# A change to a kernel

A Trainium2 kernel in raw Bass. Each change is traced through the code before it is run; then its result is given, and at the end why.

## The inputs

From the reference program:

~~~python
D_MODEL = 2048
BATCH = 1
SEQ = 256
DEPTH = 1
HEAD_DIM = 128
N_HEADS_A = 8
N_HEADS_B = 8
D_A = N_HEADS_A * HEAD_DIM
D_B = N_HEADS_B * HEAD_DIM
D_MIX = D_A + D_B
IDX_HEADS = 16
IDX_DIM = 64
DSA_TOPK_MAX = 256
MOBA_BLOCK = 256
MOBA_TOPK_MAX = 3
DSA_Q_CHUNK = 64
MOBA_Q_CHUNK = 16
RMS_EPS = 1e-6
NEG_INF = -1e30
COL_WIDTHS = [D_A, D_A, D_A, D_A,
              IDX_HEADS * IDX_DIM, IDX_DIM, IDX_HEADS,
              D_B, D_B, D_B, D_B]
D_IN = sum(COL_WIDTHS)
COL_SPLITS = [int(s) for s in np.cumsum(COL_WIDTHS)[:-1]]
D_MIX_2 = D_MODEL
RWKV_HEAD = 64
RWKV_WIDTH = D_MIX_2 // 2
RWKV_HEADS = RWKV_WIDTH // RWKV_HEAD
DECAY_LORA = 64
AAA_LORA = 64
GATE_LORA = 160
GN_EPS = 64e-5
QK_NOPE = 128
QK_ROPE = 64
V_HEAD = 128
MLA_WIDTH = D_MIX_2 - RWKV_WIDTH
MLA_HEADS = MLA_WIDTH // V_HEAD
Q_LORA = 512
KV_LORA = 512
ROPE_THETA = 10000.0
Q_BLOCK = 128
D_FF = 5632
CONV_W = 3
NORM_EPS = 1e-6
NEG_INF_2 = -1e30
D_IN_2 = sum(IN_SPLITS)
def setup_inputs(seed=0):
    out = dict(first_inputs(seed))
    for name, value in second_inputs(seed + 1).items():
        if name != "x":
            out[name + "_2"] = value
    return out
def setup_inputs(seed=0):
    import zlib
    import numpy as np
    out = dict(_drawn_inputs(seed))
    spreads = {}
    factors = {'b_ada': 5.589,
     'g_norm': 4.218,
     'q_norm_a': 8.0,
     'k_norm_a': 8.0,
     'k_norm_idx': 5.782,
     'q_norm_b': 8.0,
     'k_norm_b': 8.0,
     'rwkv_w2_2': 64.0,
     'rwkv_k_k_2': 27.481,
     'rwkv_gn_w_2': 16.184,
     'rwkv_gn_b_2': 45.61,
     'mla_q_norm_g_2': 8.0,
     'mla_kv_norm_g_2': 5.574,
     'ffn_conv_b_2': 27.61,
     'rwkv_k_a_2': 5.085,
     'rwkv_r_k_2': 3.729,
     'ffn_norm_g_2': 7.636}
    for name, (base, spread) in spreads.items():
        noise = np.random.default_rng([zlib.crc32(name.encode()), seed]).standard_normal(out[name].shape)
        drawn = base * np.exp(spread * noise) if base else spread * noise
        out[name] = jnp.asarray(drawn.astype(out[name].dtype))
    for name, factor in factors.items():
        out[name] = (out[name] * factor).astype(out[name].dtype)
    return out
~~~

## The kernel

This version passes the check below. Parts that the changes do not touch are left out, as marked.

~~~python
from contextlib import ExitStack
import numpy as np
import concourse.bass as bass
from concourse import mybir
F32 = mybir.dt.float32
F32R = mybir.dt.float32r
I32 = mybir.dt.int32
ALU = mybir.AluOpType
ACT = mybir.ActivationFunctionType
AX_X = mybir.AxisListType.X
ds = bass.ds
P = 128
L = 256
TT = L // P
D = 2048
KT = D // P
DH = 128
HEADS = 8
D_A = HEADS * DH
# ... lines 20 to 26 left out
SPAN = P + L
NSLOT = 4
PK = 4
PIECES = KT // PK
CH = 512
# ... lines 32 to 42 left out
MLA_W = HEADS * (DH + ROPE)
# ... lines 44 to 83 left out
class Steps:
    def __init__(self, sem, names):
        self.sem, self.names, self.at = sem, names, 0
    def mark(self, ins, name):
        assert self.names[self.at % len(self.names)] == name, (self.names[self.at % len(self.names)], name)
        self.at += 1
        ins.then_inc(self.sem, 1)
    def wait(self, eng, name, step):
        eng.wait_ge(self.sem, step * len(self.names) + (self.names.index(name) + 1))
def build(nc, a, out):
    ctx = ExitStack()
    with ctx:
        def sb(name, *shape, dt=F32):
            return ctx.enter_context(nc.sbuf_tensor(name, [P, *shape], dt))
        def sem(name):
            return ctx.enter_context(nc.semaphore(name))
        BANK = [ctx.enter_context(nc.psum_tensor(f"bank{i}", [P, 512], F32)) for i in range(8)]
        base = (nc.sbuf_base + 31) // 32 * 32
        ctx.enter_context(nc.sbuf_tensor("slab", [P, 52944], F32))
        def sb(name, off, *shape, dt=F32):
            return nc.alloc_sbuf_tensor_at(name, [P, *shape], dt, offset=base + 4 * off)
        X = sb("X", 0, TT, D)
        WR = sb("WR", 4096, NSLOT, PK * CH)
        WL = sb("WL", 4096, NSLOT, PK * CH, dt=F32R)
# ... lines 108 to 114 stand in the diff
        level0T = sb("level0T", 25216, P)[:]
        small = sb("small", 25344, 512)
        masks = sb("masks", 25856, 1216)
        causal_dist = masks[:, 0:SPAN]
        causal_mask = masks[:, SPAN:2 * SPAN]
        bias_a = masks[:, 2 * SPAN:3 * SPAN]
        slope = sb("slope", 27072, 2 * HEADS)
        ARENA = 25600
        arena = sb("arena", 27088, ARENA)
        diag = sb("diag", 52688, TT, P)
        used = [0]
        def at(off, *shape):
            n = int(np.prod(shape))
            assert off + n <= ARENA, (off, n)
            v = arena[:, off:off + n]
            used[0] = off + n
            if len(shape) == 1:
                return v
            names = "abcd"[:len(shape)]
            return v.rearrange(f"p ({' '.join(names)}) -> p {' '.join(names)}",
                               **{m: s for m, s in zip(names[1:], shape[1:])})
        def col(name, j=0, n=1):
            g, row, _ = VEC[name]
# ... lines 138 to 156 left out
        Z1 = at(4096, 2, TT, D_A)
        QT = at(8192, 2, HEADS, L)
        KTT = at(12288, 2, HEADS, L)
        XN = [at(o, D) for o in (5120, 19968)]
        rows = at(16384, 4, P)
        stage = at(16896, 2, TT, CH)
        square = at(18944, TT, CH)
        QI = at(19968, 8, L)
        S_sb = at(16896, 2, SPAN)
        Pr = at(17664, 2, SPAN)
        PTs = at(18432, 2, SPAN)
        KI = at(22016, TT, KW)
        KIT = at(23200, L)
        KIX = at(22176, TT, 2, P)
        KB = at(22688, 2, L)
        relu = at(23200, 2, CH)
        score = at(24224, SPAN)
        work = at(24608, SPAN)
        kin_g = at(24992, IDX_DIM)
        mod_row = at(4096, CH)
        CA = at(4608, KT, 32)
        ada_w = [at(8192 + PK * CH * i, PK * CH) for i in range(4)]
        gate_sum = at(19200, CH)
# ... lines 180 to 190 stand in the diff
        SH = at(8196, 4, L)
        S2, Pr2, PT2 = at(7168, 2, SPAN), at(7936, 2, SPAN), at(8704, 2, SPAN)
        CQ = at(9472, 4, LORA)
        YM = at(9472, TT, 1024)
        KPE = at(11520, TT, ROPE)
        CT = at(11648, 8, L)
        QN = at(13696, HEADS, L)
        KN = at(15744, HEADS, L)
        VM = at(17792, TT, 1024)
        QPE = at(19840, TT, 512)
        QPR = at(20864, TT, 512)
        QPT = at(21888, 4, L)
        KPX = at(22912, TT, 2, P)
        KPT = at(23424, 2, L)
        ang = at(23936, 2, TT, 32)
        turns = at(24064, 2, TT, 32)
        inv_freq = at(24192, 32)
        rope_tmp = at(24224, 4, 256)
        pos_i = arena[:, 25248:25250].bitcast(I32)
        pos = at(25250, 2)
        XN2 = at(13696, TT, D)
        hf2 = at(17792, 2, 2, L)
        hf3 = at(20864, 2, 2, L)
        cstat = small[:, 256:260]
        crstd = small[:, 260:264]
        half1 = sb("half1", 11264, 5120)
        RA = sb("RA", 16384, 2, 8, L)
        Lw = YR
        El, KKn = RA[:, 0], RA[:, 1]
        Bv = sb("Bv", 22528, 8, L)
# ... lines 221 to 261 left out
        AH = sb("AH", 27088 + 22576, 2, PK, L, dt=F32R)
        AL = sb("AL", 27088 + 13872, 2, PK, L, dt=F32R)
# ... lines 264 to 278 left out
        xT_ready, xT_taken = sem("xT_ready"), sem("xT_taken")
# ... lines 280 to 286 left out
        probsT_ready, probsT_taken, out_ready, out_taken = map(
            sem, ["probsT_ready", "probsT_taken", "out_ready", "out_taken"])
# ... lines 289 to 291 left out
        hi_ready, lo_ready, ht_ready, a_ready, c_wide = map(
            sem, ["hi_ready", "lo_ready", "ht_ready", "a_ready", "c_wide"])
# ... lines 294 to 318 left out
        def attention_pe(pe, heads, base, qk, v, Pr, PTs, beside=lambda h: None):
# ... lines 320 to 330 left out
            for h in range(heads):
# ... lines 332 to 334 left out
                for n, c0 in enumerate((0, P, 2 * P)):
                    last = pe.transpose(BANK[2 + h % 2][:, n * P:(n + 1) * P], Pr[:, h % 2, c0:c0 + P], ident[:])
# ... lines 337 to 341 left out
                if h >= 2:
                    pe.wait_ge(out_taken, 2 * (base + h - 1))
# ... lines 344 to 349 left out
        def attention_act(act, heads, base, S_sb, Pr, PTs, beside=lambda h: None):
            def exps(h):
# ... lines 352 to 354 left out
                for t, (c0, w) in enumerate(((0, P), (P, L))):
                    act.activation(Pr[:, h % 2, c0:c0 + w], S_sb[:, h % 2, c0:c0 + w], ACT.Exp,
                                   bias=nmax[:, 2 * h + t:2 * h + t + 1],
                                   accum_out=rowsum[:, 2 * h + t:2 * h + t + 1]).then_inc(probs_ready, 1)
            def turn(h):
# ... lines 360 to 362 left out
                act.activation(PTs[:, h % 2, :], BANK[2 + h % 2][:, 0:SPAN], ACT.Copy).then_inc(probsT_taken, 1)
# ... lines 364 to 370 left out
        def attention_dve(dve, own, heads, base, bias, coef, emit, S_sb, beside=lambda h: None):
            def maxima(h):
# ... lines 373 to 375 left out
                dve.scalar_tensor_tensor(out=S_sb[:, h % 2, :], in0=bias(h), scalar=coef(h),
# ... lines 377 to 379 left out
                for t, (c0, w) in enumerate(((0, P), (P, L))):
                    dve.tensor_reduce(nmax[:, 2 * h + t:2 * h + t + 1], S_sb[:, h % 2, c0:c0 + w], AX_X, ALU.max,
                                      negate=True).then_inc(max_ready, 1)
            def finish(h):
# ... lines 384 to 386 left out
                for t in range(TT):
                    emit(h, t, BANK[6 + h % 2][:, t * DH:(t + 1) * DH],
                         rsum_inv[:, 2 * h + t:2 * h + t + 1]).then_inc(out_taken, 1)
# ... lines 390 to 404 left out
        n_wo = n_gate + KT
        n_wag = n_wo + 4 * PIECES
# ... lines 407 to 416 left out
        def whole(n):
            return n_gate <= n < n_wo or n_low <= n < n_wo2
# ... lines 419 to 445 left out
        def low_part(eng, n, s, more, ready):
            w = (s, width_of(n), tiles_of(n))
            eng.wait_ge(hi_ready, more * 2 + (2 * nth(n) + s + 1))
            eng.tensor_tensor(half(WL, n % NSLOT, *w), half(WR, n % NSLOT, *w), half(WH, nth(n) % 2, *w),
                              ALU.subtract).then_inc(ready, 1)
# ... lines 451 to 471 left out
        def _(sp):
# ... lines 473 to 533 left out
            for k in range(KT):
                ada_row(n_gate + k, k, 2 * D)
            with sp.Fori(0, 4) as i:
                chunk(n_wo, w_out, i * CH, CH, shift=i * PIECES)
# ... lines 538 to 568 left out
            for s in range(2):
                for t in range(TT):
                    sp.wait_ge(fin_ready, TT * s + t + 1)
                    o = slice(s * D // 2, (s + 1) * D // 2)
# ... lines 573 to 575 left out
        def _(pool):
# ... lines 577 to 579 left out
            own.link(pool.memset(ident[:], 0.0))
            pool.affine_select(out=ident[:], in_=ident[:], compare_op=ALU.not_equal, fill=1.0, base=0,
# ... lines 582 to 591 left out
            for h in range(2 * HEADS):
                pool.memset(slope[:, h:h + 1], float(np.float32(2.0 ** (-8.0 * (h % HEADS + 1) / HEADS)))) \
# ... lines 594 to 604 left out
            lows(n_wo, n_wag)
# ... lines 606 to 689 left out
            for g in range(4):
                k = slice(8 + 2 * g, 10 + 2 * g)
                pool.wait_ge(y_hi, g + 1)
                pool.tensor_tensor(HL[:, k, :], YMT[:, 2 * g:2 * g + 2, :], HH[:, k, :], ALU.subtract).then_inc(ht_ready, 1)
# ... lines 694 to 699 left out
        CONSTS = 1 + 4 + 2 * HEADS + 1
        @block.tensor
        def _(pe):
# ... lines 703 to 719 left out
            def tok_chunk(n, pair, width, more=0, begin=lambda kk: None, rot=0):
                for q in range(PIECES):
                    wh, wl = view(WH, nth(n + q) % 2, width), view(WL, (n + q) % NSLOT, width)
                    for k in range(PK):
                        kk = q * PK + k
                        begin(kk)
                        split(n + q, k, more)
                        for t in range(TT):
                            o = slice(t * P, (t + 1) * P)
                            last = product(BANK[2 * pair + t][:, 0:width], (HH[:, (kk + rot) % KT, o], HL[:, (kk + rot) % KT, o]),
                                           (wh[:, k, :], wl[:, k, :]), kk == 0, kk == KT - 1)
                        done(k, last)
            def feat_chunk(n, pair, width, more=0, begin=lambda kk: None, pk=PK):
                for q in range(KT // pk):
                    wh, wl = view(WH, nth(n + q) % 2, width, pk), view(WL, (n + q) % NSLOT, width, pk)
                    for k in range(pk):
                        kk = q * pk + k
                        begin(kk)
                        split(n + q, k, more, pk)
                        for f in range(width // P):
                            o = slice(f * P, (f + 1) * P)
                            last = product(BANK[2 * pair + f // 2][:, (f % 2) * L:(f % 2 + 1) * L],
                                           (wh[:, k, o], wl[:, k, o]), (HH[:, kk, :], HL[:, kk, :]),
                                           kk == 0 and f % 2 == 0, kk == KT - 1)
                        done(k, last, pk)
            def wide_chunk(n, first, width, more=0, begin=lambda kk: None):
                for q in range(PIECES):
                    wh, wl = view(WH, nth(n + q) % 2, width), view(WL, (n + q) % NSLOT, width)
                    for k in range(PK):
                        kk = q * PK + k
                        begin(kk)
                        split(n + q, k, more)
                        for f in range(width // P):
                            o = slice(f * P, (f + 1) * P)
# ... lines 754 to 756 left out
                            last = pe.matmul(bank[:, 0:L], wl[:, k, o], HX[:, 0, kk, :], start=False, stop=kk == KT - 1,
                                             skip_group_check=True)
                        done(k, last)
            def ada_piece(n, k, bank):
                arrived(n)
                for g in range(4):
                    o = slice(32 * g, 32 * g + 32)
                    last = pe.matmul(bank[o, :], CW[:, k, :], WR[:, n % NSLOT, g * CH:(g + 1) * CH], start=k == 0,
                                     stop=k == KT - 1)
                last.then_inc(piece_done, 1)
            def mod_piece(n):
# ... lines 768 to 771 left out
                for g in range(4):
                    o = slice(32 * g, 32 * g + 32)
# ... lines 774 to 782 left out
            def piece(n, q, token, first, width):
                wh, wl = view(WH, nth(n) % 2, width), view(WL, n % NSLOT, width)
                for k in range(PK):
                    kk = q * PK + k
                    if kk % 2 == 0:
                        pe.wait_ge(ht_ready, kk // 2 + 1)
                    split(n, k)
                    if token:
                        for t in range(TT):
                            o = slice(t * P, (t + 1) * P)
                            last = product(BANK[first + t][:, 0:width], (HH[:, kk, o], HL[:, kk, o]),
                                           (wh[:, k, :], wl[:, k, :]), kk == 0, kk == KT - 1)
                    else:
                        for f in range(width // P):
                            o = slice(f * P, (f + 1) * P)
                            last = product(BANK[first + f // 2][:, (f % 2) * L:(f % 2 + 1) * L],
                                           (wh[:, k, o], wl[:, k, o]), (HH[:, kk, :], HL[:, kk, :]),
                                           kk == 0 and f % 2 == 0, kk == KT - 1)
                    done(k, last)
            def to_feature(src, g, first, base, scaled=False):
                bank = BANK[first + (base + g) % 2]
                if base + g >= 2:
                    pe.wait_ge(xT_taken, 2 * (base + g - 1))
                for f in range(2):
                    for t in range(TT):
                        o = bank[:, f * L + t * P:f * L + (t + 1) * P]
                        x = src[:, t, (2 * g + f) * P:(2 * g + f + 1) * P]
                        last = (pe.matmul(o, x, diag[:, t, :], start=True, stop=True) if scaled else
                                pe.transpose(o, x, ident[:]))
                last.then_inc(xT_ready, 1)
            def all_to_feature(src, kt, first, base):
                for g in range(kt // 2):
                    to_feature(src, g, first, base)
            def taken(ht, *turn):
                def begin(kk):
                    if kk % 2 == 0:
                        if turn and kk // 2 + 2 < 8:
                            turn[0](kk // 2 + 2)
                        pe.wait_ge(ht_ready, ht + kk // 2 + 1)
                return begin
            pe.wait_ge(consts_set, 1)
            pe.wait_ge(c_in, 16)
            pe.transpose(BANK[7][:, 0:KT], c_rows[0:KT, :], ident[0:KT, 0:KT]).then_inc(cT_ready, 1)
# ... lines 826 to 829 left out
            for g, r in enumerate(GROUP_ROWS):
                last = pe.transpose(BANK[6][:, g * P:g * P + r], rows[0:r, g, :], ident[0:r, 0:r])
            last.then_inc(colsT_ready, 1)
            pe.wait_ge(xn_ready, 2)
            for g in range(8):
                to_feature(X, g, 4, 0, scaled=True)
            for n in range(4, 8):
                mod_piece(n)
            for q in range(4):
                more = 8 * (q + 1)
                mod_cols(q)
                for i, (token, first, width) in enumerate(((False, 1, P), (False, 4, CH), (False, 6, CH), (True, 2, CH))):
# ... lines 842 to 845 left out
                    if q == 3 and i == 1:
                        pe.wait_ge(kiT_taken, 1)
                        for t in range(TT):
                            last = pe.transpose(BANK[0][:, t * P:t * P + P], KIT[:, t * P:(t + 1) * P], ident[:])
# ... lines 850 to 852 left out
            for lo in range(2):
                for t in range(TT):
                    last = pe.transpose(BANK[4][:, lo * L + t * P:lo * L + (t + 1) * P], KIX[:, t, lo, :], ident[:])
# ... lines 856 to 865 left out
            def index_from(s):
                def begin(kk):
                    if kk % 2 == 1:
                        index_step(s + kk // 2)
                return begin
            for b in range(2):
                for j in range(8):
                    if b == 0 and j == 0:
                        continue
                    if b == 0 and j == 1:
                        pe.wait_ge(kb_ready, 1)
                    pe.wait_ge(act_took, b * 16 + 6 + 2 * j - 2)
                    tok_chunk(n_br + PIECES * j, (j + 1) % 2, CH, more=b * (8 * PIECES),
                              **(dict(begin=index_from(8 * (j - 5))) if b == 0 and j in (5, 6) else {}))
                    if 1 <= j <= 4:
                        c = j - 1
                        pe.wait_ge(head_normed, b * 4 + c + 1)
                        for g in range(2):
                            for f in range(2):
                                for t in range(TT):
                                    h = 2 * g + f
                                    last = pe.transpose(BANK[4 + 2 * (c % 2) + g][:, f * L + t * P:f * L + (t + 1) * P],
                                                        stage[:, c % 2, t, h * P:(h + 1) * P], ident[:])
# ... lines 889 to 918 stand in the diff
            pe.wait_ge(xn_ready, 4)
            turn_x = lambda g: to_feature(X, g, 4, 16, scaled=True)
            turn_x(0)
            turn_x(1)
            wide_chunk(n_wag, 0, 3 * P, begin=taken(16, turn_x))
            for j in range(3):
                if j == 1:
                    pe.wait_ge(xT_taken, 2 * 24)
                elif j == 2:
                    pe.wait_ge(act_took, ACT_RKV + 2)
                tok_chunk(n_c + PIECES * j, 2 + (1 + j) % 2, C_WIDTH[j])
            def rkv_chunk(i, j):
                if not isinstance(i, int):
                    pe.wait_ge(raw_taken, i * 8 + (4 * j - 1))
                elif j == 0:
                    pe.wait_ge(raw_taken, 3)
                else:
                    pe.wait_ge(act_took, ACT_RKV + 6)
                wide_chunk(n_rkv + PIECES * j, 4 * j, CH, more=i * (2 * PIECES))
            for j in range(2):
                rkv_chunk(0, j)
            with pe.Fori(1, 3) as i:
                for j in range(2):
# ... lines 942 to 947 left out
            for g in range(4):
                for f in range(2):
                    for q in range(2):
                        rows_ = slice(64 * q, 64 * q + 64)
# ... lines 952 to 964 left out
            pe.wait_ge(xT_taken, 2 * 29)
# ... lines 966 to 996 left out
            pe.wait_ge(xT_taken, 2 * 31)
# ... lines 998 to 1029 left out
            attention_pe(pe, HEADS, 2 * HEADS,
# ... lines 1031 to 1035 left out
            pe.wait_ge(out_taken, 6 * HEADS)
            all_to_feature(YM, 8, 4, 31)
            pe.wait_ge(xT_taken, 2 * 35)
# ... lines 1039 to 1041 left out
            halves = (slice(0, N), slice(N, P))
# ... lines 1043 to 1139 left out
            def y_spread():
                pe.wait_ge(y_rstd_sq, 1)
                pe.wait_ge(sel_set, 1)
                for g in range(4):
                    o = slice(32 * g, 32 * g + 32)
                    pe.matmul(BANK[g][:, :], head_sel[o, :], y_scale[o, :], start=True, stop=True).then_inc(y_sum, 1)
            def out2_piece(m, begin=lambda kk: None):
# ... lines 1147 to 1149 left out
                for k in range(PK):
                    kk = q * PK + k
                    begin(kk)
                    split(n, k)
                    for t in range(TT):
                        o = slice(t * P, (t + 1) * P)
                        last = product(BANK[(4 + 2 * c) % 8 + t][:, :], (HH[:, kk, o], HL[:, kk, o]),
                                       (wh[:, k, :], wl[:, k, :]), kk == KT // 2, kk == KT // 2 - 1)
                    done(k, last)
            def attended(kk):
                if kk % 2 == 0:
                    pe.wait_ge(ht_ready, 24 + (kk - 8) // 2 + 1)
# ... lines 1162 to 1178 left out
            turn_x = lambda g: to_feature(X, g, 4, 35, scaled=True)
# ... lines 1180 to 1186 left out
            gate_up(0, begin=taken(28, turn_x))
            with pe.Fori(1, FF // CH) as i:
                gate_up(i)
            def down(g, first, final, more=0):
                pe.wait_ge(a_ready, more + (g + 1))
                for c in range(4):
# ... lines 1193 to 1196 left out
                    for k in range(PK):
                        split(n, k, more * PIECES)
                        for t in range(TT):
                            o = slice(t * P, (t + 1) * P)
# ... lines 1201 to 1210 left out
        def _(act):
            own = Chain(act, act_chain_s)
            act.dma_start(c_rows[0:KT, :], a["c"][0].rearrange("(a n) -> a n", n=P)).then_inc(c_in, 16)
            for t in range(TT):
                act.dma_start(X[:, t, :], a["x"][0, t * P:(t + 1) * P, :]).then_inc(x_in, 16)
            def high(n, more=0, first=lambda s: None):
                for s in range(2):
                    first(s)
                    if s == 0:
                        act.wait_ge(piece_in[n % NSLOT], more * (16 // NSLOT) + 16 * (n // NSLOT + 1))
                    if nth(n) >= 2 or not isinstance(more, int):
                        if s == 0:
                            act.wait_ge(half_done, more + (nth(n) - 1))
                        else:
                            act.wait_ge(piece_done, more + (SPLIT[nth(n) - 2] + 1))
                    w = (s, width_of(n), tiles_of(n))
                    act.activation(half(WH, nth(n) % 2, *w), half(WR, n % NSLOT, *w), ACT.Copy).then_inc(hi_ready, 1)
            def rest_then_next(n, more=0, following=True, rest=True):
                for q in (2, 3, 4, 5)[0 if rest else 2:4 if following else 2]:
                    high(n + q, more)
            def sqrt_of(dst, src):
                return act.activation(dst, src, ACT.Sqrt)
            def read_chunk(n, pair, dsts, func=ACT.Copy, more=0, width=CH, parts=P):
# ... lines 1234 to 1237 left out
            act.activation(cs, BANK[7][:, 0:KT], ACT.Silu).then_inc(cs_ready, 1)
# ... lines 1239 to 1243 left out
            for g in range(8):
                act.wait_ge(xT_ready, g + 1)
                act.activation(xT[:, 2 * g:2 * g + 2, :].rearrange("p f n -> p (f n)"), BANK[4 + g % 2][:, :],
                               ACT.Copy).then_inc(xT_taken, 2)
            def take_feature(dsts, base, gains=None):
                for g in range(len(dsts) // 2):
                    act.wait_ge(xT_ready, base + g + 1)
                    for f in range(2):
                        k = 2 * g + f
                        act.activation(dsts[k], BANK[4 + (base + g) % 2][:, f * L:(f + 1) * L], ACT.Copy,
                                       scale=gains[k] if gains else 1.0).then_inc(xT_taken, 1)
            def take_split(hf, groups, base, ht, n, gains=None, biases=None):
                for g in range(groups):
                    if g == 6:
                        high(n + 2)
                    act.wait_ge(xT_ready, base + g + 1)
                    if g >= 2:
                        act.wait_ge(ht_ready, ht + g - 1)
                    for f in range(2):
                        k = 2 * g + f
                        src = BANK[4 + (base + g) % 2][:, f * L:(f + 1) * L]
                        if biases:
                            ins = act.activation(hf[:, g % 2, f, :], src, ACT.Identity, bias=biases[k], scale=gains[k])
                        else:
                            ins = act.activation(hf[:, g % 2, f, :], src, ACT.Copy, scale=gains[k] if gains else 1.0)
                        ins.then_inc(xT_taken, 1)
                high(n + 3)
            for q in range(4):
                act.wait_ge(ada_done, 8 * (q + 1))
                act.activation(mod_row, BANK[0][:, :], ACT.Copy).then_inc(row_took, 1)
                high(n_in + 4 * q)
# ... lines 1275 to 1278 left out
                high(n_in + 4 * q + 1)
                if q == 3:
                    act.wait_ge(piece_done, n_in + 13)
                    act.activation(KIT, BANK[1][:, 0:L], ACT.Copy).then_inc(kiT_taken, 1)
                high(n_in + 4 * q + 2)
                high(n_in + 4 * q + 3)
            act.wait_ge(ki_ready, 1)
            for t in range(TT):
                act.activation(KI[:, t, :], BANK[0][:, t * P:t * P + KW], ACT.Copy).then_inc(act_took, 1)
            def take_queries(j):
                act.wait_ge(piece_done, n_in + 14 + j)
                for t in range(TT):
                    act.activation(QI[:, 4 * j + 2 * t:4 * j + 2 * t + 2, :].rearrange("p a n -> p (a n)"),
                                   BANK[4 + 2 * j + t][:, :], ACT.Copy).then_inc(act_took, 1)
            take_queries(0)
            high(n_br + PIECES)
# ... lines 1295 to 1297 left out
            high(n_br + PIECES + 1)
            act.wait_ge(kixT_ready, 1)
            act.activation(KB.rearrange("p a n -> p (a n)"), BANK[4][:, :], ACT.Copy).then_inc(kb_ready, 1)
# ... lines 1301 to 1307 left out
            for b in range(2):
                more = b * (8 * PIECES)
                for j in range(8):
                    n, pair = n_br + PIECES * j, (j + 1) % 2
                    scoring = b == 0 and j in (5, 6)
                    relus = lambda p: dict(first=lambda s: index_relu(8 * (j - 5) + 2 * p + s)) if scoring else {}
                    if b or j:
                        high(n + 2, more, **relus(0))
                        high(n + 3, more, **relus(1))
                    if 1 <= j <= 4:
                        act.wait_ge(head_var, b * 4 + j)
                        hr = hrstd[:, 8 * ((j - 1) % 2):8 * ((j - 1) % 2) + 8]
                        sqrt_of(hr, hr).then_inc(head_rstd, 1)
                    if (b == 0 or j < 7) and b + j:
                        high(n + 4, more, **relus(2))
                        high(n + 5, more, **relus(3))
                    if j < 4:
                        if j >= 2:
                            act.wait_ge(headT_ready, b * 4 + (j - 1))
                        read_chunk(n, pair, [stage[:, j % 2, t, :] for t in range(TT)], more=more)
                    elif j < 6:
                        read_chunk(n, pair, [V1[:, ds(b, 1), t, (j - 4) * CH:(j - 3) * CH].rearrange("p o n -> p (o n)")
                                             for t in range(TT)], more=more)
                    else:
                        read_chunk(n, pair, [Z1[:, ds(b, 1), t, (j - 6) * CH:(j - 5) * CH].rearrange("p o n -> p (o n)")
                                             for t in range(TT)], func=ACT.Silu, more=more)
                    if 1 <= j <= 4:
                        c = j - 1
                        act.wait_ge(headT_ready, b * 4 + c + 1)
                        dst = QT if c < 2 else KTT
                        for g in range(2):
                            h = 4 * (c % 2) + 2 * g
                            act.activation(dst[:, ds(b, 1), h:h + 2, :].rearrange("p o a n -> p (o a n)"),
                                           BANK[4 + 2 * (c % 2) + g][:, :], ACT.Copy,
# ... lines 1342 to 1355 stand in the diff
                    act.activation(junk[:, t, c * CH:(c + 1) * CH], X[:, t, c * CH:(c + 1) * CH], ACT.Square,
                                   accum_out=sq4[:, 4 * t + c:4 * t + c + 1]).then_inc(ssq_ready, 1)
            def norm_act(q):
                act.wait_ge(var_ready, q + 1)
                sqrt_of(rstd, rstd).then_inc(rstd_ready, 1)
            for c in range(4):
                rest_then_next(n_wo + PIECES * c, rest=c > 0)
                if c >= 1:
                    squares(c - 1, XN2, 0)
            squares(3, XN2, 0)
            for t in range(TT):
                act.dma_start(pos_i[:, t:t + 1], a["positions_2"][0, t * P:(t + 1) * P].rearrange("(p o) -> p o", o=1)) \
                   .then_inc(pos_in, 16)
            norm_act(1)
            take_split(hf2, 8, 16, 16, n_wag, [col("attn_norm_g_2", k) for k in range(KT)])
            act.wait_ge(ang_ready, 1)
            act.activation(ang.rearrange("p s t n -> p (s t n)"), turns.rearrange("p s t n -> p (s t n)"),
                           ACT.Sin).then_inc(trig_ready, 1)
            rest_then_next(n_wag, rest=False)
            for j in range(3):
                rest_then_next(n_c + PIECES * j)
                act.wait_ge(piece_done, n_c + PIECES * (j + 1))
                for t in range(TT):
                    for (b0, b1), which, (c0, c1) in C_PARTS[j]:
                        dst = KPE[:, t, :] if which == 2 else CQ[:, 2 * which + t, c0:c1]
                        ins = act.activation(dst, BANK[4 + 2 * ((1 + j) % 2) + t][:, b0:b1], ACT.Copy)
# ... lines 1382 to 1411 left out
            for part in range(4):
                dst, o = (QN, KN)[part // 2], 4 * (part % 2)
                act.wait_ge(lora_ready, part + 1)
                for t in range(TT):
                    act.activation(dst[:, o + 2 * t:o + 2 * t + 2, :].rearrange("p a n -> p (a n)"), BANK[t][:, :],
                                   ACT.Copy, scale=scale if part < 2 else 1.0).then_inc(act_took, 1)
                act.wait_ge(piece_done, n_uq + 2 * (part + 1))
                for t in range(TT):
                    if part < 2:
                        act.activation(QPE[:, t, part * 256:(part + 1) * 256], BANK[2 + t][:, 0:256], ACT.Copy,
                                       scale=scale).then_inc(act_took, 1)
                    else:
                        act.activation(VM[:, t, (part - 2) * CH:(part - 1) * CH], BANK[2 + t][:, :],
                                       ACT.Copy).then_inc(act_took, 1)
# ... lines 1426 to 1441 left out
            def gate_out(g):
# ... lines 1443 to 1448 left out
                act.activation(G[:, 2 * g:2 * g + 2, :].rearrange("p f n -> p (f n)"), BANK[g % 2][:, :],
                               ACT.Copy).then_inc(g_copied, 1)
            attention_act(act, HEADS, 2 * HEADS, S2, Pr2, PT2, lambda h: gate_out(h - 6) if h >= 6 else None)
            gate_out(2)
            gate_out(3)
            for g in range(4):
                act.wait_ge(xT_ready, 31 + g + 1)
                act.activation(YMT[:, 2 * g:2 * g + 2, :].rearrange("p f n -> p (f n)"), BANK[4 + (31 + g) % 2][:, :],
                               ACT.Copy).then_inc(xT_taken, 2)
            P_, A_ = Steps(pe_step, pe_names), Steps(act_step, act_names)
            S_, AS_ = Steps(pe_state, pe_state_names), Steps(act_state, act_state_names)
            def take(name, s, c, bank, c0, dst):
                P_.wait(act, f"{name}_{s}", c)
                A_.mark(act.activation(dst, BANK[4 * s + bank][:, c0:c0 + dst.shape[1]], ACT.Copy), f"{name}_{s}")
            def take_state(m, c):
                for s in range(2):
# ... lines 1465 to 1467 left out
                    AS_.mark(act.activation(dst, heads4(BANK[4 * s + 2][:, c0:c0 + 4 * N]), ACT.Copy), f"{name}_{s}")
# ... lines 1469 to 1486 left out
            for g in range(4):
                act.activation(HH[:, 8 + 2 * g:10 + 2 * g, :], YMT[:, 2 * g:2 * g + 2, :], ACT.Copy).then_inc(y_hi, 1)
            high(n_wo2)
# ... lines 1490 to 1492 left out
            high(n_wo2 + 1)
            act.wait_ge(y_var, 1)
            sqrt_of(y_scale, y_scale).then_inc(y_rstd_sq, 1)
            high(n_wo2 + 2)
            for g in range(4):
# ... lines 1498 to 1501 left out
                if g >= 1:
                    high(n_wo2 + 2 + g)
            for m in range(6, 4 * PIECES + 2):
                if m - 2 in WO2_END[:3]:
                    squares(WO2_END.index(m - 2), XN3, 8)
                high(n_wo2 + m)
# ... lines 1508 to 1510 left out
            take_split(hf4, 8, 35, 28, n_gu, [col("ffn_norm_g_2", k) for k in range(KT)])
# ... lines 1512 to 1528 left out
        def _(dve):
# ... lines 1530 to 1540 left out
            def make_diag(q):
                dve.wait_ge(rstd_ready, q + 1)
                for t in range(TT):
                    dve.tensor_scalar(diag[:, t, :], ident[:], rstd[:, t:t + 1], None, ALU.mult).then_inc(xn_ready, 1)
            def ht_split(hf, groups, base, first):
                for g in range(groups):
                    k = slice(first + 2 * g, first + 2 * g + 2)
                    dve.wait_ge(xT_taken, 2 * (base + g + 1))
                    own.link(dve.tensor_copy(HH[:, k, :], hf[:, g % 2]))
                    dve.tensor_tensor(HL[:, k, :], hf[:, g % 2], HH[:, k, :], ALU.subtract).then_inc(ht_ready, 1)
            def spread_c(dst):
                dve.tensor_copy(dst, cs.unsqueeze(2).to_broadcast([P, KT, 32])).then_inc(c_wide, 1)
# ... lines 1553 to 1567 left out
            for q in range(4):
                o = slice(4 * q, 4 * q + 4)
                dve.wait_ge(mod_cols_ready, q + 1)
                own.link(dve.tensor_tensor(two_rows(mod[:, 0:2 * KT])[:, :, o],
                                           BANK[0][:, 0:8].rearrange("p (j h) -> p h j", h=2),
                                           two_rows(col("b_ada", 0, 2 * KT))[:, :, o], ALU.add))
                dve.scalar_tensor_tensor(out=gs[:, o], in0=mod[:, KT + 4 * q:KT + 4 * q + 4], scalar=1.0,
                                         in1=col("g_norm", 4 * q, 4), op0=ALU.add, op1=ALU.mult).then_inc(mod_ready, 1)
                for g in (2 * q, 2 * q + 1):
                    k = slice(2 * g, 2 * g + 2)
                    dve.wait_ge(x_scaled, 2 * (g + 1))
                    own.link(dve.tensor_copy(HH[:, k, :], xT[:, k, :]))
                    dve.tensor_tensor(HL[:, k, :], xT[:, k, :], HH[:, k, :], ALU.subtract).then_inc(ht_ready, 1)
# ... lines 1581 to 1632 left out
                    own.link(dve.tensor_tensor(gt, gt, eq, ALU.add))
                    own.link(dve.tensor_scalar(gt, gt, -1.0, -NEG, ALU.add, ALU.mult))
                    own.link(dve.tensor_tensor(gt, gt, causal_dist[:, c0:c0 + w], ALU.add))
            for b in range(2):
                for j in range(4):
                    s = stage[:, j % 2]
                    flat = s.rearrange("p t n -> p (t n)")
                    sq = square.rearrange("p t n -> p (t n)")
                    dve.wait_ge(act_took, b * 16 + 6 + 2 * (j + 1))
                    own.link(dve.tensor_tensor(sq, flat, flat, ALU.mult))
                    hs, hr = hss[:, 8 * (j % 2):8 * (j % 2) + 8], hrstd[:, 8 * (j % 2):8 * (j % 2) + 8]
                    own.link(dve.tensor_reduce(hs, sq.rearrange("p (g n) -> p g n", n=DH), AX_X, ALU.add))
                    inverse_mean(hr, hs, DH).then_inc(head_var, 1)
                    dve.wait_ge(head_rstd, b * 4 + j + 1)
                    for g in range(8):
                        v = s[:, g // 4, (g % 4) * DH:(g % 4 + 1) * DH]
                        last = dve.tensor_scalar(v, v, hr[:, g:g + 1], None, ALU.mult)
                    last.then_inc(head_normed, 1)
                if b == 0:
                    choose_keys()
            dve.wait_ge(piece_done, n_gate)
            spread_c(CW[:, :, :])
            def emit(h, t, o, inv):
# ... lines 1656 to 1664 stand in the diff
                o = gate_row[:, g * CH:(g + 1) * CH]
# ... lines 1666 to 1672 stand in the diff
                    add_gate(3)
                dve.wait_ge(piece_done, n_wo + PIECES * (c + 1))
                dve.wait_ge(gate_took, c + 1)
                for t in range(TT):
                    xc = X[:, t, c * CH:(c + 1) * CH]
                    own.link(dve.tensor_tensor(wo_tmp[:, t, :], BANK[2 * (c % 2) + t][:, :],
                                               gate_row[:, c * CH:(c + 1) * CH], ALU.mult))
                    dve.tensor_tensor(xc, xc, wo_tmp[:, t, :], ALU.add).then_inc(x_updated, 1)
            norm_dve(1)
            make_diag(1)
            for j in range(32):
                own.mark(dve.memset(inv_freq[:, j:j + 1], float(np.float32(10000.0) ** np.float32(-j / 32.0))))
            dve.wait_ge(pos_in, 32)
            own.mark(dve.tensor_copy(pos, pos_i))
            own.wait()
            flat = lambda v: v.rearrange("p t n -> p (t n)")
            two_pi = 2 * np.pi
            c1 = 6.28125
            c2 = float(np.float32(int((two_pi - c1) * 2 ** 21) / 2 ** 21))
            c3 = float(two_pi - c1 - c2)
            magic = 1.5 * 2 ** 23
            for part in range(2):
                th, nt = ang[:, part], turns[:, part]
# ... lines 1696 to 1707 left out
            ht_split(hf2, 8, 16, 0)
# ... lines 1709 to 1717 left out
            own.link(dve.tensor_tensor(SH[:, 0:3, :], RAW[:, 0:3, 0:L], RAW[:, 0:3, 1:L + 1], ALU.subtract))
# ... lines 1719 to 1724 left out
            def rotate(dst, src, t, heads, emit=None):
# ... lines 1726 to 1732 left out
                return (dve.tensor_tensor(dst[:, :, 0:32], tmp[0], tmp[1], ALU.subtract),
# ... lines 1734 to 1745 left out
            with dve.Fori(0, 3) as i:
                own.enter(i, 4)
                for j in range(2):
# ... lines 1749 to 1752 left out
                    own.link(dve.tensor_tensor(SH, RAW[:, :, 0:L], RAW[:, :, 1:L + 1], ALU.subtract))
# ... lines 1754 to 1775 left out
            own.link(dve.tensor_tensor(e4, e4, small[:, 296:328].unsqueeze(2).to_broadcast([P, 32, C]), ALU.subtract))
            own.link(dve.tensor_tensor(fac, end_s, mid_s, ALU.subtract))
            own.link(dve.tensor_tensor(fac[:, :, 0:NCH - 1], fac[:, :, 0:NCH - 1], mid_s[:, :, 1:NCH], ALU.add))
            dve.tensor_copy(small[:, 505:506], small[:, 328:329]).then_inc(fac_raw, 1)
            dve.tensor_tensor(fl(Lw[:, :, :]), fl(El), fl(Lw[:, :, :]), ALU.subtract).then_inc(decay_summed, 1)
            dve.wait_ge(act_took, ACT_RKV + 14)
            for t in range(TT):
                x, y = rotate(QPR[:, t, :].rearrange("p (h n) -> p h n", n=ROPE),
                              QPE[:, t, :].rearrange("p (h n) -> p h n", n=ROPE), t, HEADS)
# ... lines 1785 to 1819 left out
            attention_dve(dve, own, HEADS, 2 * HEADS, lambda h: causal_mask, lambda h: 1.0, emit2, S2,
# ... lines 1821 to 1871 left out
            for g in range(4):
# ... lines 1873 to 1876 left out
                k = slice(2 * g, 2 * g + 2)
                own.link(dve.tensor_tensor(two(YR, g), two(YR, g), two(G, g), ALU.mult))
                own.link(dve.tensor_copy(HH[:, k, :], YR[:, k, :]))
                dve.tensor_tensor(HL[:, k, :], YR[:, k, :], HH[:, k, :], ALU.subtract).then_inc(g_took, 2)
# ... lines 1881 to 1887 left out
            ht_split(hf4, 8, 35, 0)
# ... lines 1889 to 1892 left out
            def split_hidden(g, dyn=None):
                tile = AC[:, PK * g:PK * (g + 1), :] if dyn is None else AC[:, ds(dyn * (2 * PK) + PK * g, PK), :]
                own.link(dve.tensor_copy(AH[:, g % 2], tile))
                dve.tensor_tensor(AL[:, g % 2], tile, AH[:, g % 2], ALU.subtract).then_inc(a_ready, 1)
# ... lines 1897 to 1959 left out
            for s in range(2):
                for t in range(TT):
                    o = slice(s * D // 2, (s + 1) * D // 2)
# ... lines 1963 to 1983 left out
~~~

## The check

Each version is built for the chip and then run in the instruction-level simulator with its race detector on. The run must end, and the outputs must be finite and agree with the reference within bounds. A version can fail by a data race, a semaphore race, a deadlock, NaN or inf, wrong values, a read of memory that it has not written, or a refusal by the build. The simulator fills memory that was never written with NaN and refuses most reads of bytes that still belong to an earlier tile.

## Change 1, to the kernel above

~~~diff
--- before.py
+++ after.py
@@ -108,7 +108,6 @@
         WH = sb("WH", 12288, 2, PK * CH, dt=F32R)
         HX = sb("HX", 16384, 2, KT, L, dt=F32R)
         HH, HL = HX[:, 0], HX[:, 1]
-        CW = sb("CW", 16384, KT, 32)
         YR = sb("YR", 20480, 8, L)
         cols = sb("cols", 24576, 4 * P)
         ident = sb("ident", 25088, P)
@@ -180,11 +179,13 @@
         xT = at(0, KT, L)
         c_rows = at(16896, P)
         gate_row = at(19968, D)
+        CW = at(24224, KT, 32)
         group_col = ident[:].rearrange("p (g m) -> p g m", m=32)[:, :, 0]
         half_col = small[:, 400:402]
         ones = level0T
         wo_tmp = at(10752, 2, CH)
-        hf1 = at(16896, 2, 2, L)
+        Y_TURNS = (7, 9, 11, 13)
+        y_bank = lambda g: BANK[1] if g < 4 else BANK[4 + g % 2]
         RKV = at(0, 24, L)
         HWA, HG0, HG1 = (at(6144 + 256 * i, L) for i in range(3))
         RAW = at(7168, 4, L + 1)
@@ -889,30 +890,47 @@
                         last.then_inc(headT_ready, 1)
             pe.wait_ge(c_wide, 2)
             pe.wait_ge(act_took, ACT_RKV)
+            def turn_y(g):
+                if g < 4:
+                    pe.wait_ge(out_taken, 4 * (g + 1))
+                    if g:
+                        pe.wait_ge(ht_ready, 8 + g)
+                else:
+                    if g == 4:
+                        pe.wait_ge(out_taken, 4 * HEADS)
+                    pe.wait_ge(ht_ready, 8 + g - 1)
+                for f in range(2):
+                    for t in range(TT):
+                        last = pe.transpose(y_bank(g)[:, f * L + t * P:f * L + (t + 1) * P],
+                                            Z1[:, g // 4, t, (2 * (g % 4) + f) * P:(2 * (g % 4) + f + 1) * P], ident[:])
+                last.then_inc(xT_ready, 1)
             def gate_piece(h):
                 ada_piece(n_gate + h, h, BANK[0])
+                if h in Y_TURNS:
+                    turn_y(Y_TURNS.index(h))
             attention_pe(pe, 2 * HEADS, 0,
                          lambda h, t: [(QT[:, h // HEADS, h % HEADS, t * P:(t + 1) * P],
                                         KTT[:, h // HEADS, h % HEADS, 0:(t + 1) * P])],
                          lambda h, k: V1[:, h // HEADS, k, (h % HEADS) * DH:(h % HEADS + 1) * DH], Pr, PTs,
                          gate_piece)
-            pe.wait_ge(out_taken, 4 * HEADS)
-            def turn_y(g):
-                to_feature(Z1[:, g // 4], g % 4, 4, 8 + g // 4 * 4)
             def gate_chunk(g):
                 o = slice(32 * g, 32 * g + 1)
                 if g >= 2:
                     pe.wait_ge(gate_took, g - 1)
                 pe.matmul(BANK[6 + g % 2][:, :], ones[o, :], gate_sum[o, :], start=True, stop=True).then_inc(gate_ready, 1)
-            turn_y(0)
-            turn_y(1)
             pe.wait_ge(row_took, 5)
-            gate_chunk(0)
-            gate_chunk(1)
+            def y_turned(kk):
+                if kk in (2, 4, 6, 8):
+                    turn_y(kk // 2 + 3)
+                if kk == 10:
+                    gate_chunk(0)
+                    gate_chunk(1)
+                if kk % 2 == 0:
+                    pe.wait_ge(ht_ready, 8 + kk // 2 + 1)
             for c in range(4):
                 if c >= 2:
                     pe.wait_ge(x_updated, 2 * (c - 1))
-                tok_chunk(n_wo + PIECES * c, c % 2, CH, **(dict(begin=taken(8, turn_y)) if c == 0 else {}))
+                tok_chunk(n_wo + PIECES * c, c % 2, CH, **(dict(begin=y_turned) if c == 0 else {}))
                 if c == 0:
                     gate_chunk(2)
                     gate_chunk(3)
@@ -1342,14 +1360,25 @@
                                            scale=qgain[:, ds(b + (0 if c < 2 else 2), 1)]).then_inc(headT_taken, 1)
             act.wait_ge(piece_done, n_gate)
             act.dma_start(gate_row, a["b_ada"][0:1, 2 * D:3 * D].to_broadcast([P, D])).then_inc(bgate_in, 16)
+            def take_y(g):
+                act.wait_ge(xT_ready, 8 + g + 1)
+                act.activation(HH[:, 2 * g:2 * g + 2, :].rearrange("p k n -> p (k n)"), y_bank(g)[:, :],
+                               ACT.Copy).then_inc(xT_taken, 2)
             def gate_then_high(h):
+                if h in Y_TURNS:
+                    take_y(Y_TURNS.index(h))
                 if h == 2 * HEADS - 1:
                     act.wait_ge(piece_done, n_gate + KT)
                     act.activation(gate_sum, BANK[0][:, :], ACT.Copy).then_inc(row_took, 1)
                 if h >= 2 * HEADS - 2:
                     high(n_wo + h - (2 * HEADS - 2))
             attention_act(act, 2 * HEADS, 0, S_sb, Pr, PTs, gate_then_high)
-            take_split(hf1, 8, 8, 8, n_wo)
+            take_y(4)
+            take_y(5)
+            high(n_wo + 2)
+            take_y(6)
+            take_y(7)
+            high(n_wo + 3)
             def squares(c, junk, base):
                 for t in range(TT):
                     act.wait_ge(x_updated, base + 2 * c + t + 1)
@@ -1656,9 +1685,19 @@
                 b, hh = h // HEADS, h % HEADS
                 z = Z1[:, b, t, hh * DH:(hh + 1) * DH]
                 return dve.scalar_tensor_tensor(out=z, in0=o, scalar=inv, in1=z, op0=ALU.mult, op1=ALU.mult)
+            def split_y(g):
+                k = slice(2 * g, 2 * g + 2)
+                dve.wait_ge(xT_taken, 2 * (8 + g + 1))
+                dve.tensor_tensor(HL[:, k, :], y_bank(g)[:, :].rearrange("p (k n) -> p k n", k=2), HH[:, k, :],
+                                  ALU.subtract).then_inc(ht_ready, 1)
+            def split_early(h):
+                if h in Y_TURNS:
+                    split_y(Y_TURNS.index(h))
             attention_dve(dve, own, 2 * HEADS, 0,
                           lambda h: bias_a if h < HEADS else causal_dist,
-                          lambda h: slope[:, h:h + 1], emit, S_sb)
+                          lambda h: slope[:, h:h + 1], emit, S_sb, split_early)
+            for g in range(4, 8):
+                split_y(g)
             dve.wait_ge(bgate_in, 16)
             def add_gate(g):
                 dve.wait_ge(gate_ready, g + 1)
@@ -1666,7 +1705,6 @@
                 dve.tensor_tensor(o, o, BANK[6 + g % 2][:, :], ALU.add).then_inc(gate_took, 1)
             add_gate(0)
             add_gate(1)
-            ht_split(hf1, 8, 8, 0)
             for c in range(4):
                 if c == 1:
                     add_gate(2)
~~~

### Trace

1. The hunks in order.
   - `CW` leaves slab 16384 (inside `HX`) for arena 24224.
   - `hf1` goes; `Y_TURNS` and `y_bank` arrive (BANK[1] for g<4, else BANK[4 + g % 2]).
   - PE: `turn_y(0..3)` run inside attention at h = 7, 9, 11, 13 and 4..7 inside the first `n_wo` chunk; gate chunks 0 and 1 move to kk=10. Semaphores: out_taken, ht_ready, xT_ready.
   - ACT: `take_y` copies PSUM straight to `HH`, incrementing xT_taken by 2; `take_split(hf1...)` goes.
   - DVE: `split_y` writes `HL` from PSUM minus `HH`, incrementing ht_ready; `ht_split(hf1...)` goes.

2. `CW` space. KT*32 = 512 words, so 24224..24736, under ARENA 25600. Which names share it? `score` 24224..24608, the first 128 words of `work`, and later `rope_tmp` 24224..25248. `relu` is 23200..24224 and stops exactly short; `inv_freq` ends at 24224; `kin_g` starts at 24992. `spread_c(CW[:, :, :])` stands on DVE after `choose_keys()` and after `dve.wait_ge(piece_done, n_gate)`, so the key-choice scratch is dead if only DVE uses it; its lines are partly left out. PE reads `CW` only after `pe.wait_ge(c_wide, 2)`. `rope_tmp` is DVE work far behind x_updated and piece_done for `n_wo`, hence after every gate piece. Closed.

3. Why the move matters: `HH` starts at 16384, and `take_y(0)` writes it while `ada_piece` still runs for h = 8..15. The old `CW` would have been overwritten; the new one is outside 16384..24576 of the slab, since the arena starts at slab 27088.

4. Counts. The opening phase leaves xT_ready = 8, xT_taken = 16, ht_ready = 8 (four q, two groups each). `take_y(g)` waits xT_ready 9+g; `split_y(g)` waits xT_taken 2*(9+g), so 18 for g=0 and 32 for g=7; each `take_y` adds 2. ht_ready ends at 16. The later code uses bases 16 and 16, matching `taken(16, turn_x)` and `take_split(hf2, 8, 16, 16, ...)`. Each count has one incrementing engine in this phase.

5. `turn_y` data. g=0 at h=7 waits out_taken 4: heads 0 and 1, two emits each. It reads `Z1[:, 0, t, 0:128]` and the next 128 columns, those heads. g=3 at h=13 waits 16, heads 0..7, the last of branch 0. g=4 waits 32, all heads. Right columns each time, four 128-column transposes filling one 512-word bank.

6. BANK[1] reuse in attention. Printed attention uses 2+h%2, 6+h%2 and BANK[0] for gates; the score bank is left out, but BANK[4], BANK[5] are the remaining natural pair. The previous reader of BANK[1], the j=7 chunk copy, is covered by `pe.wait_ge(act_took, ACT_RKV)`. For g=1..3, `pe.wait_ge(ht_ready, 8 + g)` means `split_y(g-1)` is done, and that itself waited for ACT's copy. ACT and DVE both read the bank, but `dve.wait_ge(xT_taken, ...)` keeps them apart, so there is no collision.

7. Does the first chunk overwrite BANK[1] too early? `tok_chunk(n_wo, 0)` writes BANK[0] and BANK[1] at kk=0, and `y_turned(0)` waits only ht_ready 9. `split_y(3)`, which gives 12, still reads BANK[1]. The explicit waits up to there reach 11. Is there an indirect order? DVE calls `split_early(13)` beside head 13. PE at head 15 has `pe.wait_ge(out_taken, 2 * (base + h - 1))` = 28, meaning both emits of head 13 are done, and it transposes `Pr` of head 15, which needs max_ready from DVE's maxima of head 15. If the beside call stands before finish(13) or before maxima(15), strict FIFO on VectorE, as the Trainium skill's PSUM page gives it, puts `split_y(3)` ahead of one of these. The call order (DVE loop) is left out. A loop of maxima(h+1), beside(h), finish(h), or one with beside after finish, both place head 13's beside before maxima(15). A double-buffered `S_sb` makes a longer lead unlikely. Closed on that condition.

8. Deadlock inside attention. At h=7 PE turns with a wait satisfied long before; ACT `take_y(0)` waits for that; DVE `split_y(0)` waits for ACT. PE's next dependence on this split is `ht_ready` 9 at h=9, two heads later. A cycle would need ACT to demand maxima that DVE issues after its own beside, before ACT's beside; those loops are left out. With each engine preparing head h+1 and then calling beside(h), the chain runs PE, ACT, DVE with no back edge.

9. First chunk. kk=2: turn 4 waits ht 11, then the chunk waits 10. kk=4: turn 5 waits 12. kk=6: turn 6 waits 13, so `split_y(4)` has released BANK[4]. kk=8: turn 7 waits 14, so `split_y(5)` has released BANK[5]; the chunk then waits 13 for `HH[8:10]`. kk=14 waits 16. All splits depend on earlier turns and on ACT's `take_y`.

10. ACT beside this: `take_y(4)`, `take_y(5)`, then `high(n_wo + 2)`, which needs piece `n_wo` (kk=0..3) finished. PE gets through kk=3 and turn 5 at kk=4 without it, since `high(n_wo)` and `high(n_wo + 1)` ran at h=14, 15. `take_y(6)` follows turn 6 at kk=6; `take_y(7)` follows turn 7, which comes before kk=8's `split`. `high(n_wo + 3)` needs piece `n_wo+1`, through kk=7. No cycle.

11. Gate chunks at kk=10: BANK[6], BANK[7] are free since out_taken 32 was met at kk=2; `gate_sum` is covered by `pe.wait_ge(row_took, 5)`, which also frees BANK[0]. DVE reaches `add_gate(0)` after `split_y(7)`, which needs nothing from gates. `gate_chunk(2)` after c=0 waits gate_took 1, reached once all splits end.

12. `HH`/`HL` overwritten under a reader? The branch chunks that read them precede `turn_y(0)` on PE, and matmuls complete in program order. `HL` is written after ACT's wait, later still.

13. Operands: ACT PSUM fp32 to F32R Copy is what `high` does for `WH`; `split_y` has one PSUM tensor input and one SBUF input, within the one-PSUM-input rule. `HH` holds the rounded value, and the residual uses the same unrounded PSUM data, so the split is numerically as before.

14. After the phase, `turn_x(0)` rewrites BANK[4], and its xT_taken 30 alone does not cover DVE's read in `split_y(6)`. `pe.wait_ge(xn_ready, 4)` precedes it, and DVE raises that in `make_diag(1)`, after all splits. Closed.

15. Weighing: no certain fault on the printed lines. The riskiest access is the kk=0 write of BANK[1] against `split_y(3)`, closed by out_taken 28 or head 15's maxima on DVE, with a small doubt left by the hidden loop order. A data race there, or a stall from a different beside order, would be the next candidates. The forecast is a pass.

Verdict before the run: it passes the check (chance of passing: 80 in 100).

### Result

The version failed with a data race.

~~~text
PsumBankConflict: PSUM bank conflict (core 0): PE WRITE(bank1) and the earlier DVE READ(bank1) both use PSUM bank 1, partitions 0-31, and nothing orders them: the earlier instruction is DVE instruction #321 and engine PE is only synchronized with DVE instructions through #320.
Prior Instruction I-12021 : DVE TensorTensor wait:S[xT_taken]>=24 out=[dt.float32r@HX_53_set+5632:[[8192, 128], [1, 512]]] in=[dt.float32@bank1_set:[[512, 128], [1, 512]], dt.float32r@HX_53_set+1536:[[8192, 128], [1, 512]]] op=AluOpType.subtract  update:S[ht_ready]++1
Current Instruction I-4069 :  PE Matmult out=[dt.float32@bank1_set:[[512, 128], [1, 512]]] in=[dt.float32r@WH_52_set:[[4096, 128], [1, 512]], dt.float32r@HX_53_set+128:[[8192, 128], [1, 128]]] start_tensor_calc=True stop_tensor_calc=False tile_size=(128, 128) tile_position=(0, 0) 
~~~

## Trying a fix

Step 7 named this pair, PE's kk=0 write of BANK[1] and `split_y(3)` (the message's `xT_taken` >= 24), but closed it wrongly. #320 is likely head 13's second emit, out_taken 28; #321 follows. PE needs ht_ready 12 before kk=0, where its wait is only 9.

~~~diff
--- before.py
+++ after.py
@@ -921,4 +921,6 @@
             pe.wait_ge(row_took, 5)
             def y_turned(kk):
+                if kk == 0:
+                    pe.wait_ge(ht_ready, 12)
                 if kk in (2, 4, 6, 8):
                     turn_y(kk // 2 + 3)
~~~

ht_ready 12 is raised by `split_y(3)`, which itself waits for ACT's fourth `take_y`, so both reads of BANK[1] end before the first matmul. That split depends only on the turn at h=13, already issued, so no cycle arises. The later banks look covered by out_taken 32 and ht_ready 13 and 14. The remaining risk is a second fault behind this one, in the left-out lines or in the overlaps of the moved `CW`. Chance of passing: 86 in 100.

The patched version passed the check.

The run confirms that the wait for 12 orders BANK[1] and that the check finds nothing behind it; the patched version was not run on a chip. The patch cures the fault. It gives up overlap of the chunk's start with `split_y(3)`, and holds the t=0 write to BANK[0] too. "#320 is likely" guesses at the left-out loop. "depends only on the turn at h=13" is false: `split_y(3)` also waits for ACT's copy.

## Why change 1 failed

The Trainium skill's PSUM page decides the case: a TensorE write and a VectorE read of one bank and quadrant at once raise `PSUM_COLLISION`, with wrong data. Before the change the y turns went through BANK[4] and BANK[5] and DVE split from `hf1` in SBUF, so DVE had no read of BANK[1] for the first chunk to meet. A chip would be harmed whenever the two overlap; not run.

The trace in hindsight. Step 7 found the pair and the missing count, then closed it with "Closed on that condition". The condition was that head 13's `split_early` precedes head 15's maxima or head 13's emits on DVE, and the message refutes it. `out_taken` 28 proves only that head 13's emits are done, and the beside call may follow them. "A double-buffered `S_sb` makes a longer lead unlikely" was a guess: two slots let head 15's maxima run once head 13's scores are spent.

The printed code showed enough to keep the question open. The explicit waits stop at 11, and `out_taken` 32 is awaited only at kk=2, after the write at kk=0. Step 6 showed each BANK[1] reuse among turns guarded by `ht_ready`; the chunk is the reuse after `turn_y(3)` and lacks that guard. Step 8 assumed a similar order; its finding of no deadlock held all the same, since the patched version ran to its end. Step 2's list of names over `CW` misses `AH`, which covers arena 22576 to 24624; `split_hidden` writes it only in the feed-forward part, so no harm follows. Step 13 is wrong about `high`: it copies `WR`, which lies in SBUF, to `WH`, so it is no precedent for a copy from PSUM to F32R; the build and the passing run accept that copy. Step 15 ranked this race as the next candidate but still forecast a pass.

To carry over. When a change makes an engine read a PSUM bank directly, count the reader's last increment and require the bank's next writer on another engine to wait for that count, or for an event that the code shows to come after it. An assumed order of that reader among its engine's other work does not do.
